# A change to a kernel

A Trainium2 kernel in raw Bass. Each change is traced through the code before it is run; then its result is given, and at the end why.

## The inputs

From the reference program:

~~~python
D_MODEL = 1024
BATCH = 1
SEQ = 256
DEPTH = 2
CHUNK = 64
N_MIXERS = 2
HG_HEADS = 8
HG_KEY = 128
HG_VAL = D_MODEL // HG_HEADS
HG_KEY_TOT = HG_HEADS * HG_KEY
SW_Q_HEADS = 16
SW_KV_HEADS = 4
SW_HEAD_DIM = D_MODEL // SW_Q_HEADS
SW_GROUP = SW_Q_HEADS // SW_KV_HEADS
WINDOW = 128
WINDOW_CHUNKS = WINDOW // CHUNK
ROPE_THETA = 500000.0
ROPE_DIM = SW_HEAD_DIM // 4
D_FF = 2816
FFN_RES_WEIGHT = 0.5
NORM_EPS = 1e-6
N_ADA = 9
N_HGRN = (DEPTH + 1) // 2
N_SWA = DEPTH // 2
kernel_name = "hybrid_hgrn2_swa_sink_macaron_adaln"
_drawn_inputs = setup_inputs
def setup_inputs(seed: int = 0) -> dict:
    key = jax.random.key(seed)
    ks = jax.random.split(key, 24)
    D = D_MODEL
    def w(k, shape, fan_in):
        return jax.random.normal(k, shape, jnp.float32) * fan_in ** -0.5
    def small(k, shape, s=0.02):
        return jax.random.normal(k, shape, jnp.float32) * s
    offsets = jax.random.randint(ks[2], (BATCH, 1), 0, 64) * CHUNK
    positions = (offsets + jnp.arange(SEQ, dtype=jnp.int32)[None, :]).astype(jnp.int32)
    return {
        "x": jax.random.normal(ks[0], (BATCH, SEQ, D), jnp.float32),
        "c": jax.random.normal(ks[1], (BATCH, D), jnp.float32),
        "positions": positions,
        "ada_w": w(ks[3], (DEPTH, D, N_ADA * D), D),
        "ada_b": small(ks[4], (DEPTH, N_ADA * D)),
        "norm_g": 1.0 + small(ks[5], (DEPTH, 3, D)),
        "ffn1_w_gu": w(ks[6], (DEPTH, D, 2 * D_FF), D),
        "ffn1_w_down": w(ks[7], (DEPTH, D_FF, D), D_FF),
        "ffn2_w_gu": w(ks[8], (DEPTH, D, 2 * D_FF), D),
        "ffn2_w_down": w(ks[9], (DEPTH, D_FF, D), D_FF),
        "hg_w_in": w(ks[10], (N_HGRN, D, 2 * HG_KEY_TOT + 2 * D), D),
        "hg_lower_bounds": small(ks[11], (DEPTH + 1, HG_KEY_TOT), 0.1),
        "hg_norm_g": 1.0 + small(ks[12], (N_HGRN, D)),
        "hg_w_out": w(ks[13], (N_HGRN, D, D), D),
        "sw_w_qkv": w(ks[14], (N_SWA, D, (SW_Q_HEADS + 2 * SW_KV_HEADS) * SW_HEAD_DIM), D),
        "sw_b_qkv": small(ks[15], (N_SWA, (SW_Q_HEADS + 2 * SW_KV_HEADS) * SW_HEAD_DIM)),
        "sw_sinks": jax.random.normal(ks[16], (N_SWA, SW_Q_HEADS), jnp.float32),
        "sw_w_out": w(ks[17], (N_SWA, SW_Q_HEADS * SW_HEAD_DIM, D), SW_Q_HEADS * SW_HEAD_DIM),
        "sw_b_out": small(ks[18], (N_SWA, D)),
        "final_norm_g": 1.0 + small(ks[19], (D,)),
    }
def setup_inputs(seed=0):
    import zlib
    import numpy as np
    out = dict(_drawn_inputs(seed))
    spreads = {}
    factors = {'norm_g': 3.182,
     'hg_lower_bounds': 8.0,
     'hg_norm_g': 8.0,
     'sw_b_qkv': 5.114,
     'sw_sinks': 64.0,
     'sw_b_out': 28.519,
     'final_norm_g': 8.316}
    for name, (base, spread) in spreads.items():
        noise = np.random.default_rng([zlib.crc32(name.encode()), seed]).standard_normal(out[name].shape)
        drawn = base * np.exp(spread * noise) if base else spread * noise
        out[name] = __import__('jax').numpy.asarray(drawn.astype(out[name].dtype))
    for name, factor in factors.items():
        out[name] = (out[name] * factor).astype(out[name].dtype)
    return out
~~~

## The kernel

This version passes the check below. Parts that the changes do not touch are left out, as marked.

~~~python
from contextlib import ExitStack
import numpy as np
import concourse.bass as bass
from concourse import mybir
ALU = mybir.AluOpType
ACT = mybir.ActivationFunctionType
AX = mybir.AxisListType.X
F32 = mybir.dt.float32
F32R = mybir.dt.float32r
I32 = mybir.dt.int32
U8 = mybir.dt.uint8
P = 128
D = 1024
T = 256
KT = D // P
TG = T // P
# ... lines 17 to 25 left out
NP_HG = 4
# ... lines 27 to 42 left out
ADA_SWA = 65
# ... lines 44 to 80 left out
def hgrn_steps():
    out = []
    for w in range(18):
        if w >= 6 and (w - 6) % 3 == 0:
            out.append((w, (w - 6) // 3, "O"))
        if w >= 7 and (w - 7) % 3 == 0 and (w - 7) // 3 < NP_HG:
# ... lines 87 to 89 left out
        if 3 <= w < 15:
            p, g = (w - 3) // 3, (w - 3) % 3
            out += [(w, p, s) for s in (["D", 0, 1], [2, 3, 4], [5, 6, 7])[g]]
    return out
def trunk(nc, x, c, positions, ada_w, ada_b, norm_g, ffn1_w_gu, ffn1_w_down, ffn2_w_gu, ffn2_w_down,
# ... lines 95 to 98 left out
    with ExitStack() as ctx:
# ... lines 100 to 104 left out
        ada_raw = sb("ada_raw", [P, 2, UNIT])
# ... lines 106 to 110 left out
        mix = sb("mix", [P, KT, T])
# ... lines 112 to 133 left out
        osd = sb("osd", [P, 2 * TG])
        orstd = sb("orstd", [P, 2 * TG])
# ... lines 136 to 158 left out
        ada_step = sem("ada_step")
# ... lines 160 to 187 left out
        proj_read = sem("proj_read")
# ... lines 189 to 214 left out
        out_copied = sem("out_copied")
        stored = sem("stored")
# ... lines 217 to 220 left out
        HG_COL = [(w // 3) * 256 + (w % 3) * D if w < 12 else 3 * D + (w - 12) * 256 for w in range(16)]
        SW_COL = [D, D + 256, 0, 256, 512, 768]
# ... lines 223 to 225 left out
        def down_count(n, it, hf_):
            return 2 * UNIT_BASE[f"ffn{n}"] + ffn_job(it, f"D{hf_}") + 1
# ... lines 228 to 256 left out
        def _(sp):
            def load_unit(u, src, i=0, k=KT, free_at=None):
                slot, turn = even(u, i)
                if u < RAW:
                    if u < ADA_PE:
                        sp.wait_ge(ada_pe, u + 1)
                    else:
                        sp.wait_ge(ada_step, 8 * made(u + 2) + 8)
                else:
                    sp.wait_ge(w_lo_ready, free_at + 12 * i if free_at is not None else split_count(u - RAW))
                sp.dma_start(raw[:, slot, :].rearrange("p (k c) -> p k c", k=k), src).then_inc(raw_landed[slot], 16)
            def load_ada(a, i=0, per=0):
                if a < ADA_START:
                    dst, landed = ada_place(a)
                else:
                    before = a - 2 if a >= ADA_START + 2 else a - 4
                    sp.wait_ge(ada_step, 8 * made(before) + 8 + 8 * per * i)
                    dst, landed = ada_raw[:, a % 2, :], ada_landed[a % 2]
                src = cols(ada_w[a // 36], (a % 36) * 256 + i * 256 * per)
                sp.dma_start(dst.rearrange("p (k c) -> p k c", k=KT), src).then_inc(landed, 16)
            sp.dma_start(con[:, :], consts).then_inc(const_in, 16)
            sp.dma_start(hf[:, 0:2, :].rearrange("p a t -> p (a t)")[:, 0:448], masks).then_inc(const_in, 16)
            for layer in range(2):
                sp.dma_start(stage[0:72, layer, :], ada_b[layer].rearrange("(a b) -> a b", b=P)).then_inc(small_in, 16)
            rows = [(C_NORM, norm_g.rearrange("l s (a b) -> (l s a) b", b=P)),
# ... lines 282 to 284 left out
                    (C_BQ, sw_b_qkv[0, 0:D + 256].rearrange("(a b) -> a b", b=P)),
                    (C_BO, sw_b_out[0].rearrange("(a b) -> a b", b=P)),
                    (C_C, c[0].rearrange("(a b) -> a b", b=P))]
            for r, src in rows:
                sp.dma_start(stage[r:r + src.shape[0], 2, :], src).then_inc(small_in, 16)
            sp.dma_start(mix[:, :, :].rearrange("p (g a) t -> p g (a t)", g=TG),
                         x[0].rearrange("(g p) d -> p g d", p=P)).then_inc(x_in, 16)
            pos = positions[0:1, :].broadcast_to([P, T])
            sp.dma_start(sinb[:, :].bitcast(I32), pos).then_inc(x_in, 16)
            sp.dma_start(bv[:, :], sw_b_qkv[0:1, D + 256:D + 512].broadcast_to([P, T])).then_inc(x_in, 16)
            sp.dma_start(sink_all[:, :], sw_sinks.broadcast_to([P, 2 * KT])).then_inc(x_in, 16)
            for a in range(ADA_PE):
                load_ada(a)
                load_ada(ADA_PE + a)
            def ada_behind(n, it, i=0):
                if n == 3:
                    return [None, None]
                ada0, per = ADA_FFN[n]
                units = [(ada0 + per * it + t, i, 2 * per) for t in range(per)]
                return units + [None] * (2 - per)
            def ffn_loads(n, it, i=0):
                u = UNIT_BASE[f"ffn{n}"] + 3 * it
                free = [2 * UNIT_BASE[f"ffn{n}"] + 6 * (it - 2) + j + 1 for j in (2, 3, 7)] if it >= 2 else [None] * 3
                c0 = it * 256 + i * 512
                ada = ada_behind(n, it - 1, i) if it else behind
                load_unit(u, cols(GU[n], c0), i, free_at=free[0])
                load_unit(u + 1, cols(GU[n], c0 + DFF), i, free_at=free[1])
                if ada[0]:
                    load_ada(*ada[0])
                load_unit(u + 2, DOWN[n].rearrange("(a p) c -> p a c", p=P)[:, bass.ds(2 * it + 4 * i, 2), :], i, 2,
                          free_at=free[2])
                if ada[1]:
                    load_ada(*ada[1])
            behind = [None, None]
            def ffn_stream(n):
                first = 3 if n == 1 else 2
                for it in range(first):
                    ffn_loads(n, it)
                if n == 3:
                    load_ada(ADA_LAST)
                    load_ada(ADA_LAST + 1)
                with sp.Fori(0, (NIT - first) // 2) as i:
                    ffn_loads(n, first, i)
                    ffn_loads(n, first + 1, i)
                if n != 1:
                    ffn_loads(n, NIT - 1)
                if n == 3:
                    load_ada(ADA_LAST + 2)
                return ada_behind(n, NIT - 1)
            behind = ffn_stream(0)
            for w in range(16):
                load_unit(UNIT_BASE["hgrn"] + w, cols(hg_w_in[0], HG_COL[w]))
                if w < 2:
                    load_ada(*behind[w])
                if w in HG_ADA:
                    load_ada(ADA_HGRN + HG_ADA.index(w))
            for w in range(4):
                load_unit(UNIT_BASE["hgrn"] + 16 + w, cols(hg_w_out[0], w * 256))
            behind = [None, None]
            behind = ffn_stream(1)
            behind = ffn_stream(2)
            for w in range(6):
                load_unit(UNIT_BASE["swa"] + w, cols(sw_w_qkv[0], SW_COL[w]))
# ... lines 348 to 364 stand in the diff
        at_t = [at_0, ffn_f]
        sg_t = m512[11:13]
        o_t, osd_t = m512[13], m512[14]
        ql_t = [m512[15][:, 0, :], m512[15][:, 1, :], rstd[:, :]]
        rq_t, rk_t = m512[0:4], m512[4:6]
        vt_t, vmix_t = m512[6], m512[7]
        raw_t = m512[8:10]
        rope_t = m512[10:12]
        p_t, pt_t = m512[12:14], m512[14:16]
        rkmix_t = at_0
        Q_BANK = [3, 0, 2, 3]
        def raw_half(slot, half, kind):
            if kind == "D":
                return raw[:, slot, half * HALF:(half + 1) * HALF]
            return raw_cols(slot)[:, :, half * P:(half + 1) * P]
        def ring_half(ring, slot, kind):
            v = ring[:, slot, :]
            return v if kind == "D" else v.rearrange("p (k c) -> p k c", k=KT)
        def split_hi(act, job, unit, half, kind, i=0):
            slot, turn = even(unit, i)
            act.wait_ge(raw_landed[slot], 16 * (turn + 1))
            if job >= JOBS:
                act.wait_ge(w_used, job + 12 * i - JOBS + 1)
            nc.scalar.activation(ring_half(w_hi, job % JOBS, kind), raw_half(slot, half, kind), ACT.Copy)\
                .then_inc(w_hi_ready, 1)
        def split_lo(dve, job, unit, half, kind, i=0):
            slot = unit % RAW
            dve.wait_ge(w_hi_ready, job + 12 * i + 1)
            ins = nc.vector.tensor_tensor(ring_half(w_lo, job % JOBS, kind), raw_half(slot, half, kind),
                                          ring_half(w_hi, job % JOBS, kind).bitcast(F32), ALU.subtract)
            ins.then_inc(w_lo_ready, 1)
        def stage_jobs(b, place):
            if b == 6:
                return []
            name = POST[b]
            u = UNIT_BASE[name]
            if name.startswith("ffn"):
                jobs = [(2 * u, u, 0, "C"), (2 * u + 1, u + 1, 0, "C")] + half_jobs(int(name[3]), 0, 0)
            else:
                jobs = unit_jobs(u) + unit_jobs(u + 1)
            places = {0: {7: jobs[:2], "end": jobs[2:]},
                      2: {1: jobs[:1], 3: jobs[1:3], 5: jobs[3:]},
                      5: {1: jobs[:1], 3: jobs[1:3], 5: jobs[3:]}}.get(b, {"early": jobs[:2], "sums": jobs[2:3], 7: jobs[3:4], "end": jobs[4:]})
            return places.get(place, [])
        def shift_col(b):
            return (b // 3) * 72 + 24 * (b % 3)
        BEHIND = (1, 3, 4, 6)
        def unit_jobs(u):
            return [(2 * u, u, 0, "C"), (2 * u + 1, u, 1, "C")]
        def half_jobs(n, it, hf_):
            u = UNIT_BASE[f"ffn{n}"]
            jb = 2 * u
            if hf_ == 0:
                return [(jb + ffn_job(it, "G1"), u + 3 * it, 1, "C"), (jb + ffn_job(it, "U1"), u + 3 * it + 1, 1, "C"),
                        (jb + ffn_job(it, "D0"), u + 3 * it + 2, 0, "D")]
            jobs = []
# ... lines 421 to 423 left out
            return jobs + [(jb + ffn_job(it, "D1"), u + 3 * it + 2, 1, "D")]
# ... lines 425 to 463 left out
        def _(act):
# ... lines 465 to 516 left out
            def out_evac(m):
                act.wait_ge(out_t, 2 * m + 2)
                dst = mix[:, :, :].rearrange("p (g a) t -> p g (a t)", g=TG)[:, :, m * P:(m + 1) * P]
                nc.scalar.activation(dst, psum[m % 4][:, 0:T].rearrange("p (g t) -> p g t", g=TG), ACT.Copy)\
                    .then_inc(out_copied, 2)
# ... lines 522 to 541 left out
            def hgrn():
# ... lines 543 to 545 left out
                def proj_evac(w):
                    bank = psum[w % 4][:, :].rearrange("p (a t) -> p a t", a=2)
                    act.wait_ge(w_used, 2 * (u + w + 1))
                    if w < 12 and w % 3 == 2:
# ... lines 550 to 552 left out
                        nc.scalar.activation(v_t[p % 2][:, :, :], bank, ACT.Copy).then_inc(proj_read, 1)
# ... lines 554 to 556 left out
                    if w >= 12 or w % 3 == 0:
                        evac[0] += 1
                        if w:
                            act.wait_ge(fk_ready, min(w // 3, NP_HG))
# ... lines 561 to 565 left out
                    ins.then_inc(proj_read, 1)
                    if w < 12 and w % 3 == 1:
                        p = w // 3
                        act.wait_ge(proj_read, w + 1)
# ... lines 570 to 578 left out
                def mix_round(p):
                    act.wait_ge(gates_used, NP_HG + p + 1)
                    nc.scalar.activation(h_hi[:, 2 * p:2 * p + 2, :], mix[:, 2 * p:2 * p + 2, :], ACT.Copy)\
                        .then_inc(mix_hi, 1)
                for w in range(18):
# ... lines 584 to 586 left out
                    if w == 16:
                        act.wait_ge(w_used, 2 * (u + 16))
                        for p in range(NP_HG - 1):
# ... lines 590 to 592 left out
                    for c_, (ws, p, s) in enumerate(STEPS):
# ... lines 594 to 602 left out
                        if s == "S":
                            act.wait_ge(chain_mm, c_ + 1)
                            nc.scalar.activation(osd[:, :], chain_bank(c_)[:, 0, 0:2 * TG], ACT.Sqrt, scale=8.0,
                                                 bias=eps_t[:, 0:1]).then_inc(osd_ready, 1)
                mix_round(NP_HG - 1)
# ... lines 608 to 696 left out
        def _(pe):
# ... lines 698 to 710 left out
            xin = mix[:, :, :].rearrange("p (g a) t -> p g (a t)", g=TG)
            for m in range(KT):
                for g in range(TG):
# ... lines 714 to 717 left out
            def ada_reduce(a, step=0, i=0):
                pe.wait_ge(ada_step, 8 * made(a) + 8 * step * i + 8)
                if made(a):
                    pe.wait_ge(ada_out, made(a) + step * i)
                col = 2 * (a % 2)
                for t in range(2):
                    ins = nc.tensor.matmul(psum[ADA_BANK][:, col + t:col + t + 1],
                                           acc[:, a % 2, t * P:(t + 1) * P], ones[:, 0:1], start=True, stop=True)
                ins.then_inc(ada_sum, 1)
# ... lines 727 to 750 left out
            for a in range(ADA_PE):
                ada_product(a)
                ada_turn_row(a)
                ada_reduce(ADA_PE + a)
# ... lines 755 to 770 left out
            def down(n, it, hf_, i=0, first=False, last=False):
                u = UNIT_BASE[f"ffn{n}"]
                job = 2 * u + ffn_job(it, f"D{hf_}")
# ... lines 774 to 787 left out
            def iteration(n, it, i=0):
                for hf_ in range(2):
                    gate_up(n, it, hf_, i)
                    a, step = ada_before(n, it, hf_)
                    if a is not None:
                        ada_reduce(a, step, i)
# ... lines 794 to 797 left out
            def ffn(n):
# ... lines 799 to 806 left out
                if last is not None:
                    ada_reduce(last)
# ... lines 809 to 826 left out
            def proj_tokens(unit, bank):
                pe.wait_ge(w_lo_ready, 2 * unit + 2)
                s = (2 * unit) % JOBS
                for g in range(TG):
                    tok = slice(g * P, (g + 1) * P)
# ... lines 832 to 837 left out
            def out_part(u, b, m, ks):
                unit, t = u + m // 2, m % 2
                if 0 in ks:
                    pe.wait_ge(w_lo_ready, 2 * unit + t + 1)
                for k in ks:
                    if m == 0 or k == ks[0]:
                        pe.wait_ge(mix_lo, 4 * (b == 5) + k // 2 + 1)
                    hi, lo = w_tiles(2 * unit + t, k)
                    ins = product(y_acc(m), hi, lo, h_hi[:, k, :], h_lo[:, k, :], k == 0 and t == 0, k == KT - 1,
                                  group=True)
                if KT - 1 in ks:
                    ins.then_inc(w_used, 1)
            def hgrn():
                u = UNIT_BASE["hgrn"]
                def chain(c_, p, s):
                    if c_ >= 3:
                        _, pp, prev = STEPS[c_ - 3]
                        if prev == "O":
                            pe.wait_ge(osq_ready, pp + 1)
                        elif prev == "S":
                            pe.wait_ge(osd_ready, pp + 1)
                        elif prev == "B":
                            pe.wait_ge(o_normed, pp + 1)
                        else:
                            pe.wait_ge(chain_read_dve, sum(x_[2] not in ("O", "S", "B") for x_ in STEPS[:c_ - 2]))
                    bank = chain_bank(c_)
                    q, k = q_t[p % 2], k_t[p % 2]
                    if s == "D":
                        pe.wait_ge(gates_used, p + 1)
                        pe.wait_ge(fk_ready, p + 1)
                        for hh in range(2):
                            for g in range(TG):
                                tok = slice(g * P, (g + 1) * P)
                                ins = nc.tensor.matmul(bank[:, hh, tok], k[:, hh, tok], q[:, hh, tok],
                                                       start=True, stop=True)
                    elif s == "O":
                        pe.wait_ge(chain_read_dve, 9 * (p + 1))
                        pe.wait_ge(proj_read, 3 * p + 3)
                        v, at = v_t[p % 2], at_view(p)
                        for hh in range(2):
                            vc = slice(hh * P, (hh + 1) * P)
                            nc.tensor.matmul(bank[:, hh, :], v[:, 0, vc], at_t[p % 2][:, 2 * hh, :],
                                             start=True, stop=False, skip_group_check=True)
                            ins = nc.tensor.matmul(bank[:, hh, P:T], v[:, 1, vc], at[:, 2 * hh + 1, 0, :],
                                                   start=False, stop=True, skip_group_check=True)
                    elif s == "S":
                        pe.wait_ge(osq_ready, p + 1)
                        for g in range(2 * TG):
                            ins = nc.tensor.matmul(bank[:, 0, g:g + 1], osd_t[:, g // TG, (g % TG) * P:(g % TG + 1) * P],
                                                   inv_d[:, 0:1], start=True, stop=True)
                    elif s == "B":
                        pe.wait_ge(orstd_ready, p + 1)
                        for g in range(2 * TG):
                            ins = nc.tensor.matmul(bank[:, g // TG, (g % TG) * P:(g % TG + 1) * P],
                                                   orstd[:, g:g + 1].broadcast_to([P, P]), con[:, K_ID:K_ID + P],
                                                   start=True, stop=True)
                    else:
                        pe.wait_ge(chain_in, 8 * p + s + 1)
                        kl = k if s == 0 else kl_t[s % 3]
                        ql = ql_view(s)
                        for hh in range(2):
                            if s == 7:
                                ins = nc.tensor.matmul(bank[:, 0, hh * P:(hh + 1) * P], kl[:, hh, 0:P],
                                                       ql[:, hh, :], start=True, stop=True)
                                continue
                            for g in range(TG):
                                ins = nc.tensor.matmul(bank[:, 0, (hh * TG + g) * 64:(hh * TG + g + 1) * 64],
                                                       kl[:, hh, g * P:(g + 1) * P], ql[:, hh, g * 64:(g + 1) * 64],
# ... lines 906 to 915 stand in the diff
                        if w < 12 and w % 3 == 2:
                            proj_tokens(u + w, psum[w % 4])
                        else:
                            proj(u + w, psum[w % 4], 1, w == 0)
# ... lines 920 to 925 stand in the diff
                    out_part(u + 16, 2, m, range(2 * NP_HG - 2, KT))
                pe.wait_ge(proj_read, 16)
                for m in range(4, KT):
                    out_part(u + 16, 2, m, range(KT))
            def swa():
                u = UNIT_BASE["swa"]
                def ring_wait(i):
                    if i < 2:
                        return
                    kind, j = RING45[i - 2]
                    if kind in "CR":
                        pe.wait_ge(rope_done, j + 1)
                    else:
                        pe.wait_ge(p_exp, 5 * (j + 1))
                def rotate(r):
                    pe.wait_ge(sw_evac, 2 * max(r, 1))
                    for what in ("C", "R") if r < 2 else ("R",):
                        ring_wait(RING_AT[(what, r)])
                        bank = psum[4 + RING_AT[(what, r)] % 2]
                        if r < 2:
                            for t in range(2):
                                c0 = K_DUP + (t if what == "C" else 2 + t) * P
                                ins = nc.tensor.matmul(bank[:, t * T:(t + 1) * T], con[:, c0:c0 + P],
                                                       raw_t[0][:, r, :], start=True, stop=True)
                        else:
                            ins = nc.tensor.matmul(bank[:, :].rearrange("p (a t) -> p a t", a=2),
                                                   con[:, K_PERM:K_PERM + P], raw_t[(r - 1) % 2][:, :, :],
                                                   start=True, stop=True)
                    ins.then_inc(rope_mm, 1)
                def scores(b):
                    jh, n = b // 4, b % 4
                    ring_wait(RING_AT[("S", b)])
                    pe.wait_ge(rope_done, 4 + 2 * jh)
                    if n == 2:
                        pe.wait_ge(k_mixed, jh + 1)
                    keys = {0: slice(0, CH), 1: slice(0, 2 * CH), 2: slice(0, 2 * CH), 3: slice(2 * CH, 4 * CH)}[n]
                    for hh in range(2):
                        if hh:
                            pe.wait_ge(s_half, b + 1)
                        for rr in range(2):
                            half = slice(64 * hh, 64 * hh + 64)
                            k = rkmix_t[half, 2 * jh + rr, keys] if n == 2 else rk_t[jh][half, rr, keys]
                            q = rq_t[2 * jh + rr][half, :, :].rearrange("p a t -> p (a t)")[:, n * P:(n + 1) * P]
                            col = (2 * rr + hh) * P
                            ins = nc.tensor.matmul(psum[s_bank(b)][:, col:col + keys.stop - keys.start], q, k,
                                                   start=True, stop=True)
                        if hh == 0:
                            ins.then_inc(s_half, 1)
                    ins.then_inc(s_mm, 1)
                def turn(b):
                    keys = CH if b % 4 == 0 else 2 * CH
                    pe.wait_ge(p_norm, b + 1)
                    if b >= 2:
                        pe.wait_ge(pt_copied, b - 1)
                    elif b == 0:
                        pe.wait_ge(ada_out, made(ADA_LAST))
                    for jj in range(4):
                        ins = nc.tensor.transpose(psum[6 + b % 2][0:keys, jj * P:(jj + 1) * P],
                                                  p_block(b)[:, jj, 0:keys], con[:, K_ID:K_ID + P])
                    ins.then_inc(pt_mm, 1)
                def outputs(b):
                    jh, n = b // 4, b % 4
                    keys = CH if n == 0 else 2 * CH
                    pe.wait_ge(pt_copied, b + 1)
                    pe.wait_ge(sw_v, 2)
                    for rr in range(2):
                        r = 2 * jh + rr
                        if n == 2:
                            v = vmix_t[:, 0, r * 64:(r + 1) * 64]
                        else:
                            v = vt_t[0:keys, n // 2, r * 64:(r + 1) * 64]
                        for hh in range(2):
                            dst = psum[r][64 * hh:64 * hh + 64, :].rearrange("p (a t) -> p a t", a=2)
                            ins = nc.tensor.matmul(dst[:, :, n * CH:(n + 1) * CH], v,
                                                   pt_block(b)[0:keys, 2 * rr + hh, :].rearrange(
                                                       "p (a t) -> p a t", a=2), start=True, stop=True)
                    ins.then_inc(o_mm, 1)
# ... lines 1003 to 1025 stand in the diff
                scores(1)
                rotate(4)
                q_tile(3, 1)
                turn(0)
                scores(2)
                rotate(5)
                for b in range(2, 9):
                    turn(b - 1)
                    outputs(b - 2)
                    if b < 7:
                        scores(b + 1)
                    if b >= 6:
                        out_part(u + 6, 5, b - 6, range(4))
                out_part(u + 6, 5, 3, range(4))
                outputs(7)
                for m in range(4):
                    out_part(u + 6, 5, m, range(4, KT))
                for m in range(4, KT):
                    out_part(u + 6, 5, m, range(KT))
            ffn(0)
            mean_squares(1)
            hgrn()
            mean_squares(2)
            ffn(1)
            mean_squares(3)
            ffn(2)
            mean_squares(4)
            swa()
            mean_squares(5)
            ffn(3)
            mean_squares(6)
            for m in range(KT):
                pe.wait_ge(hf_ready, 48 + m + 1)
                if m >= 4:
                    pe.wait_ge(out_copied, 2 * (m - 3))
                for g in range(TG):
                    ins = nc.tensor.transpose(psum[m % 4][:, g * P:(g + 1) * P], hf[:, m % 4, g * P:(g + 1) * P],
                                              con[:, K_ID:K_ID + P])
                ins.then_inc(out_t, 2)
        @block.vector
        def _(dve):
            link = [0]
            def step(ins):
                link[0] += 1
                ins.then_inc(dve_link, 1)
            def linked(ins):
                step(ins)
                dve.wait_ge(dve_link, link[0])
            nc.vector.memset(ones[:, :], 1.0).then_inc(const_set, 1)
            nc.vector.memset(inv_d[:, :], 1.0 / D).then_inc(const_set, 1)
            nc.vector.memset(eps_t[:, :], EPS).then_inc(const_set, 1)
            dve.wait_ge(const_in, 32)
            nc.vector.tensor_copy(mask_t[:, :, :].rearrange("p a b -> p (a b)"),
                                  hf[:, 0:2, :].rearrange("p a t -> p (a t)")[:, 0:448])
            for t, (dst, n) in enumerate(((adab[:, 0:72], 72), (adab[:, 72:144], 72), (vec[:, :], C_ROWS))):
                dve.wait_ge(stage_t, 3)
                nc.vector.tensor_copy(dst, psum[4][:, t * P:t * P + n]).then_inc(vec_ready, 1)
# ... lines 1083 to 1091 left out
            for t in range(2):
                half = slice(64 * t, 64 * t + 64)
                linked(nc.vector.tensor_copy(sink[half, :].rearrange("p (r h) -> p r h", h=2),
                                             sink_all[half, :].rearrange("p (r a h) -> p a r h", a=2, h=2)[:, t]))
# ... lines 1096 to 1120 left out
            def ada_finish(a, step=0, i=0):
                dve.wait_ge(ada_sum, made(a) + step * i + 1)
                col = 2 * (a % 2)
                at = bass.ds(2 * a + 2 * step * i, 2)
                nc.vector.tensor_tensor(adac[:, at], psum[ADA_BANK][:, col:col + 2], adab[:, at], ALU.add)\
                    .then_inc(ada_out, 1)
            dve.wait_ge(c_ready, 1)
            for a in range(ADA_PE, ADA_START):
# ... lines 1129 to 1135 left out
                if a > ADA_PE:
                    ada_finish(a - 1)
# ... lines 1138 to 1140 left out
            ada_finish(ADA_START - 1)
# ... lines 1142 to 1144 left out
            def stage_part(b):
# ... lines 1146 to 1177 left out
                if b in BEHIND[:3]:
                    last = ada_of(BEHIND.index(b), NIT - 1, 1)[0]
                    if last is not None:
                        ada_finish(last)
# ... lines 1182 to 1201 left out
            def ffn_half(n, it, hf_, i=0):
# ... lines 1203 to 1227 left out
                if prev is not None:
                    ada_finish(prev, prev_step, i)
# ... lines 1230 to 1242 left out
            def hgrn():
                u = UNIT_BASE["hgrn"]
                def proj_evac(w):
                    if w < 12 and w % 3:
                        return
                    dve.wait_ge(proj_read, w + 1)
# ... lines 1249 to 1251 left out
                    if w >= 12:
                        ins = nc.vector.tensor_tensor(mix[:, 2 * p:2 * p + 2, :], mix[:, 2 * p:2 * p + 2, :],
# ... lines 1254 to 1258 left out
                def make(p, s):
                    q, k, f = q_t[p % 2], k_t[p % 2], f_t[p % 2]
                    if s == "D":
# ... lines 1262 to 1288 left out
                def double(p, s):
                    if s == "D" or s == LEVELS - 1:
# ... lines 1291 to 1296 left out
                def take(c_, p, s):
# ... lines 1298 to 1309 left out
                    if s == "D":
# ... lines 1311 to 1313 left out
                        ins = nc.vector.tensor_tensor(at[:, :, 0, :],
                                                      bank.rearrange("p a (g t) -> p (a g) t", g=TG), eye, ALU.mult)
# ... lines 1316 to 1330 left out
                def normed(c_, p):
                    for hh in range(2):
                        j = 2 * p + hh
                        ins = nc.vector.scalar_tensor_tensor(out=mix[:, j, :], in0=o_t[:, hh, :],
# ... lines 1335 to 1337 left out
                def mix_rest(p):
                    dve.wait_ge(mix_hi, p + 1)
                    nc.vector.tensor_tensor(h_lo[:, 2 * p:2 * p + 2, :], mix[:, 2 * p:2 * p + 2, :],
                                            h_hi[:, 2 * p:2 * p + 2, :].bitcast(F32), ALU.subtract)\
                        .then_inc(mix_lo, 1)
                for w in range(19):
# ... lines 1344 to 1346 left out
                    if w == 16:
                        for p in range(NP_HG - 1):
# ... lines 1349 to 1371 left out
                    if one:
                        ada_finish(a)
                mix_rest(NP_HG - 1)
# ... lines 1375 to 1377 left out
            def swa():
                u = UNIT_BASE["swa"]
                def rope(r):
                    src = psum[4 + RING_AT[("C", r)] % 2][:, :].rearrange("p (a t) -> p a t", a=2) if r < 2 \
                        else raw_t[(r - 1) % 2]
                    dst = rk_t[r] if r < 2 else rq_t[r - 2]
                    cb = cosb[:, :].unsqueeze(1).broadcast_to([P, 2, T])
                    sb_ = sinb[:, :].unsqueeze(1).broadcast_to([P, 2, T])
                    dve.wait_ge(rope_mm, r + 1)
                    if r:
                        dve.wait_ge(rope_done, r)
                    nc.vector.tensor_tensor(rope_t[0][:, :, :], src[:, :, :], cb, ALU.mult)
                    linked(nc.vector.tensor_tensor(
                        rope_t[1][:, :, :], psum[r_bank(r)][:, :].rearrange("p (a t) -> p a t", a=2), sb_, ALU.mult))
                    if r < 2:
                        ins = nc.vector.tensor_tensor(dst[:, :, :], rope_t[0][:, :, :], rope_t[1][:, :, :], ALU.add)
                    else:
                        by_chunk = dst[:, :, :].rearrange("p a t -> p (a t)")\
                            .rearrange("p (n a c) -> p a n c", a=2, c=CH)
                        ins = nc.vector.tensor_tensor(
                            by_chunk, rope_t[0][:, :, :].rearrange("p a (n c) -> p a n c", c=CH),
                            rope_t[1][:, :, :].rearrange("p a (n c) -> p a n c", c=CH), ALU.add)
                    ins.then_inc(rope_done, 1)
                def evac_v():
                    dve.wait_ge(w_used, 2 * (u + 2))
                    nc.vector.tensor_tensor(
                        vt_t[:, :, :], psum[2][:, :].rearrange("p (a t) -> p a t", a=2),
                        bv[:, :].unsqueeze(1).broadcast_to([P, 2, T]), ALU.add).then_inc(sw_v, 1)
                    dve.wait_ge(sw_v, 1)
                    nc.vector.tensor_copy(vmix_t[0:64, 0, :], vt_t[0:64, 1, :])
                    nc.vector.tensor_copy(vmix_t[64:P, 0, :], vt_t[64:P, 0, :]).then_inc(sw_v, 1)
                def bound(b):
                    jh, n = b // 4, b % 4
                    keys = CH if n == 0 else 2 * CH
                    st = stat[:, b % 2, :, :]
                    dve.wait_ge(s_mm, b + 1)
                    if b >= 2:
                        dve.wait_ge(p_exp, 5 * (b - 1))
                    snk = sink[:, 4 * jh:4 * jh + 4]
                    linked(nc.vector.tensor_reduce(
                        st[:, 0, :], psum[s_bank(b)][:, :].rearrange("p (j t) -> p j t", j=4)[:, :, 0:keys], AX,
                        ALU.max))
                    linked(nc.vector.scalar_tensor_tensor(out=st[:, 1, :], in0=st[:, 0, :], scalar=0.125, in1=snk,
                                                          op0=ALU.mult, op1=ALU.max))
                    nc.vector.tensor_scalar(st[:, 2, :], st[:, 1, :], -1.0, None, ALU.mult)
                    nc.vector.tensor_tensor(st[:, 3, :], snk, st[:, 1, :], ALU.subtract).then_inc(s_max, 1)
                def norm(b):
                    keys = CH if b % 4 == 0 else 2 * CH
                    st = stat[:, b % 2, :, :]
                    dve.wait_ge(p_exp, 5 * (b + 1))
                    linked(nc.vector.tensor_tensor(st[:, 6, :], st[:, 4, :], st[:, 5, :], ALU.add))
                    linked(nc.vector.reciprocal(st[:, 7, :], st[:, 6, :]))
                    blk = p_block(b)[:, :, 0:keys]
                    nc.vector.tensor_tensor(blk, blk, st[:, 7, :].unsqueeze(2).broadcast_to([P, 4, keys]), ALU.mult)\
                        .then_inc(p_norm, 1)
                def split_unit(w):
# ... lines 1434 to 1452 stand in the diff
                rope(4)
                norm(1)
                bound(2)
                rope(5)
                for b in range(3, 9):
                    norm(b - 1)
                    if b < 8:
                        bound(b)
                    if b == 6:
                        for jp in range(2):
                            o_lo(jp)
                for jp in range(2, 4):
                    o_lo(jp)
                split_unit(8)
                split_unit(9)
            def o_lo(jp):
                dve.wait_ge(mix_hi, 4 + jp + 1)
                nc.vector.tensor_tensor(h_lo[:, 2 * jp:2 * jp + 2, :], psum[jp][:, :].rearrange("p (a t) -> p a t", a=2),
                                        h_hi[:, 2 * jp:2 * jp + 2, :].bitcast(F32), ALU.subtract).then_inc(mix_lo, 1)
            stage_part(0)
            ffn(0)
            dve.wait_ge(c_ready, 2)
            linked(nc.vector.tensor_tensor(small[:, 3, :], small[:, 0, :], small[:, 1, :], ALU.add))
            linked(nc.vector.tensor_tensor(small[:, 3, :], small[:, 3, :], small[:, 2, :], ALU.add))
            linked(nc.vector.reciprocal(small[:, 4, :], small[:, 3, :]))
            linked(nc.vector.tensor_tensor(lb[:, :], small[:, 0, :], small[:, 4, :], ALU.mult))
            nc.vector.tensor_scalar(oml[:, :], lb[:, :], -1.0, 1.0, ALU.mult, ALU.add).then_inc(lb_ready, 1)
            dve.wait_ge(c_ready, 4)
            stage_part(1)
            hgrn()
            stage_part(2)
            ffn(1)
            stage_part(3)
            ffn(2)
            stage_part(4)
            swa()
            stage_part(5)
            ffn(3)
            stage_part(6)
_INS = ["x", "c", "positions", "ada_w", "ada_b", "norm_g", "ffn1_w_gu", "ffn1_w_down", "ffn2_w_gu", "ffn2_w_down",
        "hg_w_in", "hg_lower_bounds", "hg_norm_g", "hg_w_out", "sw_w_qkv", "sw_b_qkv", "sw_sinks", "sw_w_out",
        "sw_b_out", "final_norm_g"]
def kernel(**inputs):
    import concourse.bacc as _bacc
    from concourse import mybir as _mybir
    from concourse.bass_utils import run_bass_kernel_spmd as _run
    nc = _bacc.Bacc("TRN2", target_bir_lowering=False, num_devices=1)
    arrays, args = {}, []
    for name, a in [(n, inputs[n]) for n in _INS] + list(zip(("consts", "masks"), constants())):
        a = np.ascontiguousarray(a)
        arrays[f"in_{name}_dram"] = a
        args.append(nc.dram_tensor(f"in_{name}_dram", a.shape, _mybir.dt.from_np(a.dtype), kind="ExternalInput").ap())
    out = nc.dram_tensor("out_dram", (1, T, D), _mybir.dt.float32, kind="ExternalOutput").ap()
    trunk(nc, *args, out)
    r = _run(nc, [arrays], core_ids=[0])
    return r.results[0]["out_dram"]
~~~

## The check

Each version is built for the chip and then run in the instruction-level simulator with its race detector on. The run must end, and the outputs must be finite and agree with the reference within bounds. A version can fail by a data race, a semaphore race, a deadlock, NaN or inf, wrong values, a read of memory that it has not written, or a refusal by the build. The simulator fills memory that was never written with NaN and refuses most reads of bytes that still belong to an earlier tile.

## Change 1, to the kernel above

~~~diff
--- before.py
+++ after.py
@@ -348,17 +348,19 @@
                 if w == 0:
                     load_ada(*behind[0])
                 if w in (1, 2, 5):
-                    load_ada(ADA_SWA + {1: 0, 2: 1, 5: 2}[w])
+                    load_ada(ADA_SWA + w // 2)
             for w in range(4):
                 load_unit(UNIT_BASE["swa"] + 6 + w, cols(sw_w_out[0], w * 256))
                 if w == 0:
                     load_ada(ADA_SWA + 3)
             behind = [None, None]
             ffn_stream(3)
-            sp.wait_ge(out_copied, 2 * KT)
-            sp.dma_start(out[0].rearrange("(g p) d -> p g d", p=P),
-                         mix[:, :, :].rearrange("p (g a) t -> p g (a t)", g=TG)).then_inc(stored, 16)
-            sp.wait_ge(stored, 16)
+            for t in range(2):
+                half = slice(t * D // 2, (t + 1) * D // 2)
+                sp.wait_ge(out_copied, KT * (t + 1))
+                sp.dma_start(out[0].rearrange("(g p) d -> p g d", p=P)[:, :, half],
+                             mix[:, :, :].rearrange("p (g a) t -> p g (a t)", g=TG)[:, :, half]).then_inc(stored, 16)
+            sp.wait_ge(stored, 32)
         q_t, k_t, f_t = m512[0:2], m512[2:4], m512[4:6]
         r_t, kl_t = m512[6], [m512[7], m512[8], m512[16]]
         v_t = m512[9:11]
@@ -906,10 +908,6 @@
                                                        start=True, stop=True)
                     ins.then_inc(chain_mm, 1)
                 for w in range(18):
-                    if w >= 16:
-                        pe.wait_ge(proj_read, w - 3)
-                        for m in (2 * w - 32, 2 * w - 31):
-                            out_part(u + 16, 2, m, range(2 * NP_HG - 2))
                     if w < 16:
                         if w >= 4:
                             pe.wait_ge(proj_read, w - 3)
@@ -920,6 +918,10 @@
                     for c_, (ws, p, s) in enumerate(STEPS):
                         if ws == w:
                             chain(c_, p, s)
+                    if w >= 16:
+                        pe.wait_ge(proj_read, w - 3)
+                        for m in (2 * w - 32, 2 * w - 31):
+                            out_part(u + 16, 2, m, range(2 * NP_HG - 2))
                     if w in HG_ADA:
                         ada_reduce(ADA_HGRN + HG_ADA.index(w))
                 for m in range(4):
@@ -1003,23 +1005,23 @@
                 def q_tile(i, t):
                     proj(u + 2 + i, psum[Q_BANK[i]], 4, False, (t,))
                 proj(u, psum[0], 4, True)
-                ada_reduce(ADA_SWA)
                 proj_tokens(u + 1, psum[2])
                 rotate(0)
+                ada_reduce(ADA_SWA)
+                q_tile(0, 0)
                 rotate(1)
+                q_tile(0, 1)
                 ada_reduce(ADA_SWA + 1)
-                q_tile(0, 0)
-                q_tile(0, 1)
-                ada_reduce(ADA_SWA + 2)
                 pe.wait_ge(sw_evac, 2)
                 q_tile(1, 0)
+                rotate(2)
                 q_tile(1, 1)
-                rotate(2)
-                ada_reduce(ADA_SWA + 3)
+                ada_reduce(ADA_SWA + 2)
                 pe.wait_ge(sw_v, 1)
                 q_tile(2, 0)
                 rotate(3)
                 q_tile(2, 1)
+                ada_reduce(ADA_SWA + 3)
                 scores(0)
                 pe.wait_ge(sw_evac, 4)
                 q_tile(3, 0)
@@ -1434,19 +1436,23 @@
                     for j in unit_jobs(u + w):
                         split_lo(dve, *j)
                 for w in range(4):
+                    if w == 1:
+                        rope(0)
+                        evac_v()
                     split_unit(w + 2)
+                    if w == 1:
+                        rope(1)
                     one = ada_steps(ADA_SWA + w)
                     for k in range(KT):
                         one(k)
-                    if w == 1:
-                        rope(0)
-                        evac_v()
-                        rope(1)
-                    ada_finish(ADA_SWA + w)
-                rope(2)
+                    if w:
+                        ada_finish(ADA_SWA + w - 1)
+                    if w == 2:
+                        rope(2)
                 split_unit(6)
                 rope(3)
                 split_unit(7)
+                ada_finish(ADA_SWA + 3)
                 bound(0)
                 norm(0)
                 bound(1)
~~~

### Trace

1. The diff, in order.
   - SP, SWA loads: the dictionary index becomes `w // 2`.
   - SP, end: one store of `mix` to `out` becomes two column halves, with waits on `out_copied` at 8 and 16 and on `stored` at 32.
   - PE, hgrn: the `out_part(..., range(6))` block for w = 16, 17 moves after the chain steps. It touches the y banks, `proj_read`, `mix_lo` and `w_lo_ready`.
   - PE, swa: the four `ada_reduce` calls, `rotate(1)`, `rotate(2)` and the q tiles are reordered. They touch psum 0, 2, 3, 4, 5 and `ADA_BANK`.
   - DVE, swa: `rope(0)` and `evac_v()` go before `split_unit(3)`, `rope(1)` after it, and `rope(2)` into w = 2. `ada_finish` lags one unit, with the last after `split_unit(7)`.

2. Index: w = 1, 2, 5 give `w // 2` = 0, 1, 2, the dictionary's own values. Every address and wait is identical.

3. Store. `half` is 0:512 for t = 0 and 512:1024 for t = 1, since `t * D // 2` evaluates left to right. `out_evac(m)` writes columns m*128 to m*128+127 of both token groups and adds 2. At `out_copied` 8, m = 0..3 have completed, which is columns 0..511. At 16 all eight have. Can ACT's write of m = 4 race with the first DMA? It starts at column 512, outside the half being read. ACT is the only printed incrementer, and its completion order is FIFO. Both DMAs add 16 to `stored`, and the only printed wait is 32, the full sum. The Trainium skill's DMA page warns about intermediate values when two transfers share a semaphore; none is tested here. The pattern is [128, 2, 512] on both sides with partitions in dim 0, which is legal.

4. hgrn: does anything need the early `out_part`? Its increment is `if KT - 1 in ks: ins.then_inc(w_used, 1)`, and 7 is not in range(6), so the moved call signals nobody. A later position cannot starve ACT or DVE. The chain steps now come first and wait on `osq_ready`, `orstd_ready` and `chain_read_dve`, none of which this block increments. No cycle arises.

5. hgrn: was `out_part` hiding an ordering that the chain needed? Step "S" for p = 3 waits `osq_ready` 4 before reading `osd_t`. "B" waits `orstd_ready`. Their bank reuse is guarded by the `c_ >= 3` block, and step "O" already waited `chain_read_dve` 36, covering every D and level step. Earlier rounds ran S and B with no `out_part` in front. The moved calls keep `proj_read` 13 and 14, so the proj banks of w = 12 and 13 have been evacuated before they are overwritten. The body of `chain_bank` is left out. These accesses keep their guards.

6. PE swa, first stretch: `proj(u)`, `proj_tokens(u+1, psum[2])`, `rotate(0)`, `ada_reduce(+0)`, `q_tile(0,0)`, `rotate(1)`, `q_tile(0,1)`, `ada_reduce(+1)`. DVE: split 2, steps 0, `rope(0)`, `evac_v`, split 3, `rope(1)`, steps 1, `ada_finish(+0)`. `rope(0)` needs `rope_mm` 1 from `rotate(0)`, which needs `sw_evac` 2 and units u, u+1 only. `evac_v` needs `w_used` 2(u+2), reached by `proj_tokens`. `ada_reduce(+0)` needs steps 0, issued before `rope(0)`. `q_tile(0,0)` needs split 2, also earlier. `rotate(1)` rewrites banks 4 and 5 after `ring_wait` reaches `rope_done` 1, given by `rope(0)`. `rope(1)` then gets `rope_mm` 2. There is no loop in this stretch.

7. Does `rope(0)` ahead of split 3 stall SP? Raw loads wait on earlier splits; split 3 waits only for `w_hi_ready` and SP's loads. The k evacuation on ACT is in left-out lines; the printed `split_hi` gate is `w_used`, and for unit u+3 it asks for 2u+8-JOBS. With at least four ring slots that is at most 2u+4, supplied before `rotate(0)`.

8. The lagged finish. `ada_reduce(a)` waits `ada_out` at `made(a)`, that is, the finish of a-1. +1: finish +0 stands at the end of DVE's w = 1 and needs `ada_sum` from reduce +0, already issued after `rotate(0)`. +2: finish +1 ends steps 2 and needs reduce +1. +3: finish +2 ends w = 3. Each reduce has its predecessor's finish available. Thus a PE write and a DVE read of `ADA_BANK` never overlap, which matters since the Trainium skill's PSUM page makes such a collision an error even at other columns.

9. Is `acc[:, a % 2]` overwritten too early? Steps 2 rewrite slot 0 after finish +0, which waited for reduce +0 to complete. Steps 3 rewrite slot 1 after finish +1. The opening ADA loop finishes a-1 behind its steps too, so this lag has a place in `ada_steps`, whose body is left out.

10. Middle stretch: `sw_evac` 2, `q_tile(1,0)`, `rotate(2)`, `q_tile(1,1)`, `ada_reduce(+2)`. `rotate(2)` needs `sw_evac` 4, the evacuation of q tile 0, both of whose halves are already issued. If its ring slot follows C1, it needs `rope_done` 2, from `rope(1)`, before finish +0. Could ACT's evacuation of q0 sit behind a split that needs `q_tile(1,1)`? That needs a split of unit u+6 first with six slots, an order in left-out lines. Units u+4 and u+5 ask at most 2u+6 with six slots, already reached by `q_tile(0,1)`. Nothing printed shows such an order. The split pair q20, `rotate(3)`, q21 depends on q1's evacuation in the same shape.

11. `rope(2)` on DVE comes after split 4, steps 2 and finish +1. It waits `rope_mm` 3, given by `rotate(2)` after reduce +1 and `q_tile(1,0)`, which needs split 3. Its `rope_done` 2 wait guards `rope_t`, and its source `raw_t[1]` is covered by `rotate(2)`'s `sw_evac` 4.

12. Tail. `q_tile(2,0)` needs split 4; `rotate(3)` needs `sw_evac` 6; `q_tile(2,1)` follows, then reduce +3 needs steps 3 and finish +2. DVE goes through split 6, `rope(3)`, split 7 and finish +3. None needs `scores(0)`, which itself waits `rope_done` 4 from `rope(3)`. `turn(0)` still waits `ada_out` at `made(ADA_LAST)` before writing bank 6, and finish +3 precedes `bound(0)`, so that count arrives.

13. The interleaved matmuls between the halves of q0 and q1 lie in banks 4, 5 and `ADA_BANK`. A start flag clears only its own bank, so psum 3 and 0 keep their accumulation state. Ring order among rotates and scores is unchanged.

14. Weighing: no fault follows from the printed lines. The riskiest new access is `rotate(2)` between the halves of q1, closed by `sw_evac` 4 and the ring wait; the residual doubt is ACT's left-out order. The forecast is a pass.

Verdict before the run: it passes the check (chance of passing: 86 in 100).

### Result

The version passed the check.

## Why change 1 passed

A near version failed with a data race:

~~~text
RaceCondition: Single-core race (core 0)
WRITE(ada_raw) without proper synchronization with prior op WRITE(ada_raw) that updates ada_landed1 to 480, but this WRITE only waited on ada_landed1 >= 464. Both are SDMA packets (numbered per (queue, engine) ring, over the whole run, in the order their producers registered them): prior is packets on HWDGE queue of SP (qSPDynamicHW) engines 0,1,2,3,4,5,6,7,8,9,10,11,12,13,14,15 (#201 on engine 0); current is packets on HWDGE queue of SP (qSPDynamicHW) engines 0,1,2,3,4,5,6,7,8,9,10,11,12,13,14,15 (#203 on engine 0): same ring (engine 0), but no packet from #201 up to (not including) #203 carr [cut]
[cut]
~~~

From that version to this one:

~~~diff
--- before.py
+++ after.py
@@ -349,5 +349,5 @@
                     load_ada(*behind[0])
                 if w in (1, 2, 5):
-                    load_ada(ADA_SWA + (w + 1) // 2 - 1)
+                    load_ada(ADA_SWA + w // 2)
             for w in range(4):
                 load_unit(UNIT_BASE["swa"] + 6 + w, cols(sw_w_out[0], w * 256))
@@ -356,8 +356,10 @@
             behind = [None, None]
             ffn_stream(3)
-            sp.wait_ge(out_copied, 2 * KT)
-            sp.dma_start(out[0].rearrange("(g p) d -> p g d", p=P),
-                         mix[:, :, :].rearrange("p (g a) t -> p g (a t)", g=TG)).then_inc(stored, 16)
-            sp.wait_ge(stored, 16)
+            for t in range(2):
+                half = slice(t * D // 2, (t + 1) * D // 2)
+                sp.wait_ge(out_copied, KT * (t + 1))
+                sp.dma_start(out[0].rearrange("(g p) d -> p g d", p=P)[:, :, half],
+                             mix[:, :, :].rearrange("p (g a) t -> p g (a t)", g=TG)[:, :, half]).then_inc(stored, 16)
+            sp.wait_ge(stored, 32)
         q_t, k_t, f_t = m512[0:2], m512[2:4], m512[4:6]
         r_t, kl_t = m512[6], [m512[7], m512[8], m512[16]]
@@ -907,8 +909,4 @@
                     ins.then_inc(chain_mm, 1)
                 for w in range(18):
-                    if w >= 16:
-                        pe.wait_ge(proj_read, w - 3)
-                        for m in (2 * w - 32, 2 * w - 31):
-                            out_part(u + 16, 2, m, range(2 * NP_HG - 2))
                     if w < 16:
                         if w >= 4:
@@ -921,4 +919,8 @@
                         if ws == w:
                             chain(c_, p, s)
+                    if w >= 16:
+                        pe.wait_ge(proj_read, w - 3)
+                        for m in (2 * w - 32, 2 * w - 31):
+                            out_part(u + 16, 2, m, range(2 * NP_HG - 2))
                     if w in HG_ADA:
                         ada_reduce(ADA_HGRN + HG_ADA.index(w))
~~~

The load index is the easiest place to break. `load_ada(ADA_SWA + w // 2)` gives units 65, 66 and 67 for w = 1, 2, 5. The gate `sp.wait_ge(ada_step, 8 * made(before) + 8 + 8 * per * i)` waits only for unit a - 2 and picks the slot by `a % 2`. It is therefore safe only when each unit is loaded once.

The near version's `(w + 1) // 2 - 1` gives 0, 0, 2. Unit 65 is loaded at w = 1 and again at w = 2, both times into `ada_raw` slot 1, and unit 66 is never loaded. The repeat has the same gate as the first load, so nothing orders the two DMAs. The message fits: the prior write takes `ada_landed1` to 480, while the later one had waited only for 464. Packets #201 and #203 are likely these two loads, with the weight load of w = 2 between them.

The deciding rule is the message's; the DMA skill page also says that a queue does not order two DMAs and that a completion wait is needed. In the passing version, `w // 2` alternates slots 1, 0, 1. The lagged reduces are held by `pe.wait_ge(ada_out, made(a) + step * i)`.

The trace in hindsight. The forecast was right. Step 2 decided the index: 0, 1, 2. Step 8 closed the lagged bank use.
Step 9 is false in "Steps 2 rewrite slot 0" and "Steps 3 rewrite slot 1": with `ADA_SWA = 65` the units are 67 and 68, so the slots are 1 and 0. The ordering it argues still holds.
Step 13 is false in "lie in banks 4, 5 and `ADA_BANK`": only `rotate(1)` and `rotate(2)` stand between the halves of q0 and q1, in banks 4 and 5.
Steps 5, 6, 7, 9 and 10 rest partly on left-out lines (`chain_bank`, the ring table, `JOBS`, `ada_steps`, ACT's order). The pass settles those doubts for the simulator; a chip was not run.

To carry over. When a table of load indices is replaced by a formula, evaluate it at every trip: a repeated unit passes the same slot gate twice, and its two DMAs into one slot are then unordered.
